# A change to a kernel

A Trainium2 kernel in Tile. Each change is traced through the code before it is run; then its result is given, and at the end why.

## The inputs

From the reference program:

~~~python
D_MODEL = 1024
BATCH = 1
SEQ = 256
DEPTH = 2
GDN_HEADS = D_MODEL // 256
GDN_DK = 128
GDN_DV = 128
GDN_CONV = 4
GDN_CHUNK = 64
MOBA_HEADS = D_MODEL // 128
MOBA_DH = 64
MOBA_BLOCK = 256
MOBA_TOPK = 3
MOBA_QCHUNK = 32
ROPE_DIMS = MOBA_DH // 4
ROPE_THETA = 500000.0
GDN_QK_W = GDN_HEADS * GDN_DK
GDN_V_W = GDN_HEADS * GDN_DV
MOBA_W = MOBA_HEADS * MOBA_DH
D_MIX = GDN_V_W + MOBA_W
IN_SPLITS = (GDN_QK_W, GDN_QK_W, GDN_V_W, GDN_HEADS, GDN_HEADS, GDN_V_W, MOBA_W, MOBA_W, MOBA_W)
N_IN = sum(IN_SPLITS)
D_FF = 256 * ((8 * D_MODEL // 3 + 255) // 256)
FFN_CONV = 3
DEEPNORM_ALPHA = (2 * DEPTH) ** 0.25
DEEPNORM_BETA = (8 * DEPTH) ** -0.25
LN_EPS = 1e-5
NORM_EPS = 1e-6
GRID_W = 64
CTX_LEN = 256
N_MIXERS = 2
RET_HEADS = 4
RET_QK_DIM = D_MODEL // RET_HEADS
RET_V_DIM = 2 * D_MODEL // RET_HEADS
RET_CHUNK = 128
NAT_HEAD_DIM = 32
NAT_HEADS = D_MODEL // NAT_HEAD_DIM
NAT_WIN_ROWS = 8
NAT_WIN_COLS = 16
MLP_HIDDEN = 4 * D_MODEL
ROPE_BASE = 10000.0
def setup_inputs(seed=0):
    out = dict(first_inputs(seed))
    for name, value in second_inputs(seed + 1).items():
        if name != "x":
            out[name + "_2"] = value
    return out
def setup_inputs(seed=0):
    import zlib
    import numpy as np
    out = dict(_drawn_inputs(seed))
    spreads = {}
    factors = {'gdn_norm_g': 8.0, 'ffn_conv_b': 8.0, 'ada_b_2': 3.209, 'nat_rpb_2': 64.0}
    for name, (base, spread) in spreads.items():
        noise = np.random.default_rng([zlib.crc32(name.encode()), seed]).standard_normal(out[name].shape)
        drawn = base * np.exp(spread * noise) if base else spread * noise
        out[name] = jnp.asarray(drawn.astype(out[name].dtype))
    for name, factor in factors.items():
        out[name] = (out[name] * factor).astype(out[name].dtype)
    return out
~~~

## The kernel

This version passes the check below. Parts that the changes do not touch are left out, as marked.

~~~python
from contextlib import ExitStack
import itertools
import numpy as np
import concourse.bass as bass
import concourse.tile as tile
from concourse import mybir
F32 = mybir.dt.float32
F32R = mybir.dt.float32r
AF = mybir.ActivationFunctionType
ALU = mybir.AluOpType
PSUM = bass.MemoryType.PSUM
P = 128
T = 256
D = 1024
KT = 8
FF = 2816
ALPHA = 4.0 ** 0.25
NEG = -1.0e30
ZF = True
ORDER = "0aq1bkfv"
def f32(t):
    return t.bitcast(F32)
class K:
    def __init__(self, ctx, tc, a):
        self.ctx, self.tc, self.nc, self.a = ctx, tc, tc.nc, a
        self.uid = 0
        self.cp = ctx.enter_context(tc.tile_pool(name="cp", bufs=1))
        self.wbufs = 5
        self.wp = ctx.enter_context(tc.tile_pool(name="wp", bufs=self.wbufs))
        self.xp = ctx.enter_context(tc.tile_pool(name="xp", bufs=1))
        self.lp = ctx.enter_context(tc.tile_pool(name="lp", bufs=1))
        self.pp = ctx.enter_context(tc.tile_pool(name="pp", bufs=1, space=PSUM))
        self.route("A")
        self.todo, self.loaded, self.units, self.every, self.ada_pool = [], [], 0, 6, None
        self.rows = []
        self.pre, self.early, self.between = [], [], []
        self.act_set, self.act_load, self.act_group = None, None, []
    def act(self, out, src, func, **kw):
        tc = self.tc
        name = "silu_and_others" if func == AF.Silu else "natural_log_exp_and_others"
        order = mybir.DependencyInfo(mybir.DependencyClass.NoSync, mybir.DependencyReason.DATA)
        if name != self.act_set:
            load = self.nc.scalar.preload_act_table_set(name).ins
            for i in self.act_group:
                tc.add_manual_dep(load, i.name, order, reason="table")
            self.act_set, self.act_load, self.act_group = name, load, []
        i = self.nc.scalar.activation(out, src, func, **kw).ins
        tc.add_manual_dep(i, self.act_load.name, order, reason="table")
        self.act_group.append(i)
    def pace(self):
        self.units += 1
        if self.units > 4 and self.pre:
            self.pre.pop(0)()
        if self.ada_pool and self.units % self.every == 0:
            if len(self.loaded) == 4:
                self.loaded.pop(0)()
            if self.todo:
                self.todo.pop(0)()
        if self.rows:
            self.rows.pop(0)()
    def fill(self):
        while self.loaded:
            self.loaded.pop(0)()
    def nm(self, s):
        self.uid += 1
        return f"{s}_{self.uid}"
    def const(self, name, shape, pool=None):
        t = (pool or self.cp).tile(list(shape), F32, name=self.nm(name), tag=name)
        self.pre.append(lambda: self.nc.sync.dma_start(t, self.a[name]))
        return t
    def bank(self, tag):
        return self.pp.tile([P, 512], F32, name=self.nm("ps" + tag), tag=tag, bufs=dict(A=2, B=3, M=2, D=1)[tag])
    def route(self, tags):
        self.turns = itertools.cycle(tags)
    def psa(self):
        return self.bank(next(self.turns))
    def psb(self):
        return self.bank("B")
    def psm(self):
        return self.bank("M")
    def wunit(self, src, k, c):
        nc, wp = self.nc, self.wp
        n = k * c
        self.pace()
        cut = 2 if self.early else 1
        raw = self.early.pop(0) if self.early else self.load(src, k, n)
        v = lambda t: t[:, :n].rearrange("p (k c) -> p k c", k=k)
        h = wp.tile([P, 1024], F32R, name=self.nm("wh"), tag="wh", bufs=self.wbufs)
        l = wp.tile([P, 1024], F32R, name=self.nm("wl"), tag="wl", bufs=self.wbufs)
        for i in range(cut):
            s = slice(n // cut * i, n // cut * (i + 1))
            self.split(h[:, s], l[:, s], raw[:, s])
        return v(h), v(l)
    def load(self, src, k, n):
        raw = self.wp.tile([P, 1024], F32, name=self.nm("wr"), tag="wr", bufs=4)
        self.nc.sync.dma_start(raw[:, :n].rearrange("p (k c) -> p k c", k=k), src)
        return raw
    def split(self, h, l, src):
        self.nc.scalar.activation(h, src, AF.Copy)
        self.nc.vector.tensor_tensor(l, src, f32(h), op=ALU.subtract)
    def mm_cm(self, tiles, xh, xl, ks, first=True, last=True):
        mm = self.nc.tensor.matmul
        nk = len(ks)
        for i in range(nk + 1):
            if i < nk:
                for wh, wl, ps, s, e in tiles:
                    mm(ps, wh(ks[i][0]), xh(ks[i][1]), start=first and s and i == 0, stop=False)
                    mm(ps, wl(ks[i][0]), xh(ks[i][1]), start=False, stop=False)
            if i > 0:
                for wh, wl, ps, s, e in tiles:
                    mm(ps, wh(ks[i - 1][0]), xl(ks[i - 1][1]), start=False, stop=last and e and i == nk)
    def gemm(self, groups, nk, xh, xl, w0=0, apart=False):
        for k0 in range(0, nk, 4):
            kk = min(4, nk - k0)
            tiles = []
            for w, c0, outs in groups:
                m = len(outs)
                src = w[(w0 + k0) * P:(w0 + k0 + kk) * P, c0:c0 + m * P].rearrange("(k p) c -> p k c", p=P)
                h, l = self.wunit(src, kk, m * P)
                for i, (ps, s, e) in enumerate(outs):
                    tiles.append((lambda k, h=h, i=i: h[:, k, i * P:(i + 1) * P],
                                  lambda k, l=l, i=i: l[:, k, i * P:(i + 1) * P], ps, s, e))
            fl = dict(first=k0 == 0, last=k0 + kk == nk)
            ks = [(k, k0 + k) for k in range(kk)]
            if apart and fl["last"]:
                for t in tiles:
                    self.mm_cm([t], xh, xl, ks, **fl)
            else:
                self.mm_cm(tiles, xh, xl, ks, **fl)
    def banks(self, m, ntok):
        outs = []
        per = 512 // ntok
        for i in range(m):
            if i % per == 0:
                b = self.psa()
            outs.append((b[:, (i % per) * ntok:(i % per + 1) * ntok], i % per == 0, i % per == per - 1 or i == m - 1))
        return outs
    def proj_cm(self, w, col0, ntiles, xh, xl, consume, ntok=T, nk=KT, w0=0):
        for j in range(0, ntiles, 2):
            outs = self.banks(2, ntok)
            self.gemm([(w, col0 + j * P, outs)], nk, xh, xl, w0=w0, apart=j + 2 == ntiles)
            for i in range(2):
                consume(j + i, outs[i][0])
    def proj_parts(self, w, cols, xh, xl, parts, nk=KT, w0=0):
        units = {}
        for c0 in cols:
            for k0 in range(0, nk, 4):
                src = w[(w0 + k0) * P:(w0 + k0 + 4) * P, c0:c0 + 2 * P].rearrange("(k p) c -> p k c", p=P)
                units[c0, k0] = self.wunit(src, 4, 2 * P)
        for sl, consume, after in parts:
            for n, c0 in enumerate(cols):
                if n == 1 and self.between:
                    self.between.pop(0)()
                outs = self.banks(2, T)
                for k0 in range(0, nk, 4):
                    h, l = units[c0, k0]
                    tiles = [(lambda k, i=i: h[:, k, i * P:(i + 1) * P], lambda k, i=i: l[:, k, i * P:(i + 1) * P], *outs[i])
                             for i in range(2)]
                    self.mm_cm(tiles, lambda k: xh(k)[:, sl], lambda k: xl(k)[:, sl], [(k, k0 + k) for k in range(4)],
                               first=k0 == 0, last=k0 + 4 == nk)
                for i in range(2):
                    consume(c0 // P + i, outs[i][0])
            if after:
                after()
    def proj_tm(self, w, col0, xh, xl, consume, tts):
        mm = self.nc.tensor.matmul
        ps = [self.psa() for i in range(len(tts))]
        def part(u, h, l, i0, i1):
            for i in range(i0, i1):
                ts = slice(tts[i] * P, (tts[i] + 1) * P)
                for k in range(2):
                    kk = 2 * u + k
                    mm(ps[i], xh[:, kk, ts], h[:, k], start=kk == 0, stop=False)
                    mm(ps[i], xh[:, kk, ts], l[:, k], start=False, stop=False)
                    mm(ps[i], xl[:, kk, ts], h[:, k], start=False, stop=kk == KT - 1)
        n = len(tts) // 2 if self.between else len(tts)
        units = []
# ... lines 178 to 187 left out
    def proj_tm2(self, w, col0, xh, xl, consume):
        mm = self.nc.tensor.matmul
        units = [self.wunit(w[k0 * P:(k0 + 4) * P, col0:col0 + 256].rearrange("(k p) c -> p k c", p=P), 4, 256) for k0 in (0, 4)]
        def half(i):
            ps = self.psa()
            for k in range(KT):
                h, l = units[k // 4]
                for t in range(2):
                    o = ps[:, T * t:T * t + T]
                    ts = slice((2 * i + t) * P, (2 * i + t + 1) * P)
                    mm(o, xh[:, k, ts], h[:, k % 4], start=k == 0 and t == 0, stop=False)
                    mm(o, xh[:, k, ts], l[:, k % 4], start=False, stop=False)
                    mm(o, xl[:, k, ts], h[:, k % 4], start=False, stop=k == KT - 1 and t == 1)
            for t in range(2):
                consume(2 * i + t, ps[:, T * t:T * t + T])
        return half
    def ln_begin(self, s):
        pool = self.l2 if s else self.lp
        r1 = pool.tile([P, T], F32, name=self.nm("r1"), tag="r1" + s)
        r2 = pool.tile([P, T], F32, name=self.nm("r2"), tag="r2" + s)
        return [r1, r2, None]
    def ln_add(self, st, r, n):
# ... lines 210 to 215 left out
        sq = self.lp.tile([P, T], F32, name=self.nm("sq"), tag="sq", bufs=3)
# ... lines 217 to 222 left out
    def ln_stats(self, st, scale_ones, eps, keep):
        nc = self.nc
        ps = self.psb()
# ... lines 226 to 228 left out
        rstd = self.lp.tile([P, T], F32, name=self.nm("rstd"), tag="rstd")
        m2 = self.lp.tile([P, T], F32, name=self.nm("m2"), tag="sq", bufs=3)
        nc.scalar.activation(m2, mean, AF.Square)
        if keep:
            m = self.lp.tile([P, T], F32, name=self.nm("mean"), tag="sq", bufs=3)
# ... lines 234 to 238 left out
    def rsqrt(self, out, src, eps):
        nc = self.nc
        self.act(out, src, AF.Ln, bias=eps)
        self.act(out, out, AF.Exp, scale=-0.5)
    def consts1(self):
        self.ident = self.const("ident", (P, P))
        self.ut = self.const("ut", (P, P))
        self.ones = self.cp.tile([P, P], F32, name="ones")
        self.nc.vector.memset(self.ones, 1.0)
        self.onesd = self.cp.tile([P, P], F32, name="onesd")
        self.onesv = self.cp.tile([P, P], F32, name="onesv")
        self.nc.vector.memset(self.onesd, 1.0 / D)
        self.nc.vector.memset(self.onesv, 1.0 / P)
        self.eps5 = self.cp.tile([P, 1], F32, name="eps5")
        self.eps6 = self.cp.tile([P, 1], F32, name="eps6")
        self.nc.vector.memset(self.eps5, 1e-5)
        self.nc.vector.memset(self.eps6, 1e-6)
    def ada_begin(self):
        nc, a = self.nc, self.a
        cc = self.const("cc", (P, 2 * KT))
        self.pk2 = self.const("pk2", (P, 72))
        self.adab = self.const("adab", (P, 96))
        self.sc32 = self.cp.tile([P, KT, 32], F32, name="sc32")
        nc.vector.memset(self.sc32, 0.0)
        self.mod = self.cp.tile([P, 2, 2, 48], F32, name="mod")
        def begin():
            self.act(self.sc32[:, :, 0:2], cc.rearrange("p (k m) -> p k m", m=2), AF.Silu)
        self.pre.append(begin)
        self.todo = [lambda g=g, k=k: self.ada_load(0, g, k) for g in range(3) for k in range(KT)]
    def ada_rows(self, pool):
        nc, V = self.nc, self.nc.vector
        sc = pool.tile([P, 2, D], F32, name="scb")
        def begin():
            nc.sync.dma_start(sc, self.a["ccb"])
            self.act(sc, sc, AF.Silu)
        def row(j):
            raw = pool.tile([P, D], F32, name=self.nm("at"), tag="at", bufs=3)
            nc.sync.dma_start(raw, self.a["ada_t1"][j * P:(j + 1) * P])
            for m in range(2):
                pr = pool.tile([P, D], F32, name=self.nm("apr"), tag="apr")
                V.tensor_tensor_reduce(out=pr, in0=raw, in1=sc[:, m], scale=1.0, scalar=0.0,
                                       op0=ALU.mult, op1=ALU.add, accum_out=self.mod[:, 1, m, j:j + 1])
        def end():
            for m in range(2):
                V.tensor_tensor(self.mod[:, 1, m], self.mod[:, 1, m], self.adab[:, 48:96], op=ALU.add)
            for q in (8, 32):
                V.tensor_scalar(self.mod[:, 1, :, q:q + 8], self.mod[:, 1, :, q:q + 8], 1.0, None, op0=ALU.add)
        self.rows = [lambda: None] * 8 + [begin] + [lambda j=j: row(j) for j in range(48)] + [end]
    def ada_load(self, i, g, k):
        raws = []
        for q in range(2):
            raw = self.ada_pool.tile([P, 1024], F32, name=self.nm("ar"), tag="ar", bufs=8)
            c0 = g * 2048 + q * 1024
            self.nc.sync.dma_start(raw, self.a["ada_w"][k * P:(k + 1) * P, c0:c0 + 1024])
            raws.append(raw)
        self.loaded.append(lambda: self.ada_step(i, g, k, raws))
    def ada_step(self, i, g, k, raws):
        nc = self.nc
        if k == 0:
            self.ada_ps = self.bank("D")
        for jj in range(4):
            raw = raws[jj // 2][:, 512 * (jj % 2):512 * (jj % 2) + 512]
            nc.tensor.matmul(self.ada_ps[32 * jj:32 * jj + 32], self.sc32[:, k], raw, start=k == 0, stop=k == KT - 1)
        if k == KT - 1:
            rows = raws[0][:, :512]
            nc.scalar.activation(rows, self.ada_ps, AF.Copy)
            pt = self.bank("D")
            for b in range(4):
                nc.tensor.transpose(pt[:, b * P:(b + 1) * P], rows[:, b * P:(b + 1) * P], self.ident)
            v = pt.rearrange("p (b j m) -> p b j m", b=4, j=4)
            for m in range(2):
                ab = self.adab[:, 48 * i + 16 * g:48 * i + 16 * g + 16].rearrange("p (j b) -> p b j", j=4)
# ... lines 311 to 315 left out
    def mods(self, i, m):
        return [self.mod[:, i, m, 8 * q:8 * q + 8] for q in range(6)]
    def block1(self, stop):
        nc, tc, a = self.nc, self.tc, self.a
        self.x2 = self.xp.tile([P, KT, 2 * T], F32, name="x2")
        self.xh2 = self.xp.tile([P, KT, 2 * T], F32R, name="xh2")
        self.xl2 = self.xp.tile([P, KT, 2 * T], F32R, name="xl2")
        self.x, self.xh, self.xl = (t[:, :, T:] for t in (self.x2, self.xh2, self.xl2))
        def xpart(k):
            nc.sync.dma_start(self.x[:, k:k + 2], a["xT"][k * P:(k + 2) * P].rearrange("(k p) t -> p k t", p=P))
            self.split(self.xh[:, k:k + 2], self.xl[:, k:k + 2], self.x[:, k:k + 2])
        for k in (0, 4):
            xpart(k)
            raw = self.wp.tile([P, 1024], F32, name=self.nm("wr"), tag="wr", bufs=4)
# ... lines 330 to 334 left out
        with ExitStack() as es:
            self.c1 = es.enter_context(tc.tile_pool(name="c1", bufs=1))
# ... lines 337 to 344 left out
    def hybrid(self, L, final):
        nc, tc, a = self.nc, self.tc, self.a
        pk = self.c1.tile([P, 265], F32, name=self.nm("pk"), tag="pk")
# ... lines 348 to 352 left out
        with tc.tile_pool(name=self.nm("mx"), bufs=1) as mp:
            self.mixer(L, mp)
        with tc.tile_pool(name=self.nm("aw"), bufs=1) as self.ada_pool:
            self.out_proj(L)
            with tc.tile_pool(name=self.nm("ff"), bufs=1) as fp:
                self.ffn(L, fp, final)
        self.ada_pool = None
    def mixer(self, L, mp):
# ... lines 361 to 363 left out
        t_ = lambda shape, name, **kw: mp.tile(list(shape), F32, name=self.nm(name), tag=name, **kw)
        t2 = lambda name: mp.tile([P, 4, P], F32, name=self.nm(name), tag="t2", bufs=5)
        t1 = lambda name: mp.tile([P, T], F32, name=self.nm(name), tag="t1", bufs=6)
        V, S, G, PE = nc.vector, nc.scalar, nc.gpsimd, nc.tensor
        self.route("A")
        mixh, mixl = self.xh2[:, :, :T], self.xl2[:, :, :T]
        X = (lambda k: xh[:, k, :], lambda k: xl[:, k, :])
        M = (lambda k: mixh[:, k, :], lambda k: mixl[:, k, :])
        qk = mp.tile([P, 4, 2, T], F32, name=self.nm("qk"), tag="b8")
        vT = mp.tile([P, 4, T], F32, name=self.nm("vT"), tag="a4")
        def conv(n, ps):
            cw = pk["cw"][:, n, :]
            y = t1("cy")
            S.activation(y, ps, AF.Copy, scale=cw[:, 3:4])
            for j in (2, 1, 0):
                s = 3 - j
                V.scalar_tensor_tensor(y[:, s:], ps[:, :T - s], cw[:, j:j + 1], y[:, s:], op0=ALU.mult, op1=ALU.add)
            dst = qk[:, n, 0] if n < 4 else qk[:, n - 4, 1] if n < 8 else vT[:, n - 8]
            self.act(dst, y, AF.Silu)
# ... lines 383 to 386 left out
        def gates():
            self.proj_cm(w, 1544, 4, *X, lambda n, ps: self.act(zT[:, n], ps, AF.Silu))
        if ZF: gates()
        wab = t_((P, KT, 8), "wab")
        nc.sync.dma_start(wab, a["wab"][L])
        wabh = mp.tile([P, KT, 8], F32R, name=self.nm("wabh"), tag="wabh")
        wabl = mp.tile([P, KT, 8], F32R, name=self.nm("wabl"), tag="wabl")
# ... lines 394 to 398 left out
        S.activation(lg, pab[:8, :T], AF.Copy)
        pt = self.psb()
        for c in range(2):
            PE.transpose(pt[:, c * 8:c * 8 + 8], lg[:, c * P:(c + 1) * P], self.ident[:8, :8])
        ptv = pt[:, :16].rearrange("p (c m) -> p c m", m=8)
        sp = t_((P, 2, 4), "sp")
        e1 = t_((P, 2, 4), "e1")
# ... lines 406 to 448 left out
        DT = [t2("DT") for c in range(2)]
        ATT = [t_((P, 4, P), f"ATT{c}") for c in range(2)]
        INV, ITC, ac = [[t_((P, 4, 32), f"{n}{c}") for c in range(2)] for n in ("INV", "ITC", "ac")]
        LO = [t_((P, 4, 64), f"LO{c}") for c in range(2)]
        blocks = [slice(32 * b, 32 * b + 32) for b in range(4)]
        INT = [t_((P, 4, P), f"INT{c}") for c in range(2)]
# ... lines 455 to 459 left out
        def amask(c, s):
            am = t_((P, 4, 32), "am", bufs=4)
            (V if s < 2 else G).tensor_tensor(am, ac[c], c1["mts"][:, s:s + 1, :].broadcast_to([P, 4, 32]), op=ALU.mult)
            return am
# ... lines 464 to 467 left out
        v4 = lambda ps: ps[:, :P].rearrange("p (h t) -> p h t", h=4)
        def prepare(c):
            ts = slice(c * P, (c + 1) * P)
            gb, bb = self.psb(), self.psb()
            for h in range(4):
                PE.matmul(gb[:, h * P:(h + 1) * P], gg[:, c, h:h + 1].broadcast_to([P, P]), self.ut, start=True, stop=True)
                PE.matmul(bb[:, h * P:(h + 1) * P], beta[:, c, h:h + 1].broadcast_to([P, P]), self.ident, start=True, stop=True)
            if c == 1:
                self.act(qde, v3(gb), AF.Exp)
                V.tensor_tensor(qde, qde, qk[:, :, 0, ts], op=ALU.mult)
            for h in range(4):
                V.scalar_tensor_tensor(DT[c][:, h], gb[:, h * P:(h + 1) * P], gc[:, c, h:h + 1], c1["dmask"], op0=ALU.subtract, op1=ALU.add)
            self.act(DT[c], DT[c], AF.Exp)
            kb = t2("kb")
            V.tensor_tensor(kb, v3(bb), qk[:, :, 1, ts], op=ALU.mult)
            p1, p2, p3, p4 = self.psb(), self.psb(), self.psb(), self.psb()
            for h in range(4):
                hs = slice(h * P, (h + 1) * P)
                PE.matmul(p1[:, hs], qk[:, h, 1, ts], kb[:, h], start=True, stop=True)
                PE.matmul(p2[:, hs], qk[:, h, 1, ts], qk[:, h, 0, ts], start=True, stop=True)
            V.tensor_tensor(at[c], v3(p1), DT[c], op=ALU.mult)
            V.tensor_tensor(ATT[c], v3(p2), DT[c], op=ALU.mult)
            for h in range(4):
                hs = slice(h * P, (h + 1) * P)
                PE.transpose(p3[:, hs], qk[:, h, 1, ts], self.ident)
                PE.transpose(p4[:, hs], vT[:, h, ts], self.ident)
            for h in range(4):
                hs = slice(h * P, (h + 1) * P)
                if c == 0:
                    V.tensor_scalar(kde[:, h], p3[:, hs], kds[:, h:h + 1], None, op0=ALU.mult)
                else:
                    V.tensor_scalar(kbe[:, h], p3[:, hs], bege[:, h:h + 1], None, op0=ALU.mult)
                V.tensor_scalar(vb[c][:, h], p4[:, hs], beta[:, c, h:h + 1], None, op0=ALU.mult)
            for b in blocks:
                S.activation(ac[c][b], at[c][b, :, b], AF.Copy)
            V.tensor_tensor(ITC[c], c1["mts"][:, 5:6, :].broadcast_to([P, 4, 32]), amask(c, 0), op=ALU.subtract)
            V.transpose(INV[c].rearrange("p h t -> p (h t)"), ITC[c].rearrange("p h t -> p (h t)"))
        def each(ps, lhsT, rhs, pairs=tuple((b, b) for b in blocks)):
            for h in range(4):
                for k, m in pairs:
                    PE.matmul(ps[m, 32 * h:32 * h + 32], lhsT(k, m, h), rhs[k, h], start=True, stop=True)
        b0, b1, b2, b3 = blocks
        lo, up = slice(0, 64), slice(64, P)
        def inverse(c):
            for s in range(1, 5):
                pz, px = self.psb(), self.psb()
                am = amask(c, s)
                each(pz, lambda k, m, h: am[k, h], INV[c])
                zs = t_((P, 4, 32), "zs", bufs=2)
                S.activation(zs, v4(pz), AF.Copy)
                each(px, lambda k, m, h: ITC[c][k, h], zs)
                V.tensor_tensor(INV[c], INV[c], v4(px), op=ALU.subtract)
                V.transpose(ITC[c].rearrange("p h t -> p (h t)"), INV[c].rearrange("p h t -> p (h t)"))
            pz, px, pq = self.psb(), self.psb(), self.psb()
            each(pz, lambda k, m, h: at[c][k, h, m], INV[c], ((b0, b1), (b2, b3)))
            zs = t_((P, 4, 32), "zs", bufs=2)
            for b in (b1, b3):
                S.activation(zs[b], v4(pz)[b], AF.Copy)
            each(px, lambda k, m, h: zs[k, h], ITC[c], ((b1, b0), (b3, b2)))
            each(pq, lambda k, m, h: ITC[c][k, h], zs, ((b1, b1),))
            for i, b in enumerate(blocks):
                V.tensor_copy(INT[c][b, :, b], ITC[c][b])
                if i < 2:
                    V.tensor_copy(LO[c][b, :, b], INV[c][b])
            S.activation(LO[c][b1, :, b0], v4(pq)[b1], AF.Copy, scale=-1.0)
            for k, m in ((b0, b1), (b2, b3)):
                S.activation(INT[c][k, :, m], v4(px)[k], AF.Copy, scale=-1.0)
            pz, px = self.psb(), self.psb()
            zs = t_((P, 4, 64), "zs6", bufs=2)
            for h in range(4):
                PE.matmul(pz[up, 64 * h:64 * h + 64], at[c][lo, h, up], LO[c][lo, h, :], start=True, stop=True)
            S.activation(zs[up], pz[up, :T].rearrange("p (h t) -> p h t", h=4), AF.Copy)
            for h in range(4):
                PE.matmul(px[lo, 64 * h:64 * h + 64], zs[up, h], INT[c][up, h, up], start=True, stop=True)
            S.activation(INT[c][lo, :, up], px[lo, :T].rearrange("p (h t) -> p h t", h=4), AF.Copy, scale=-1.0)
        def finish(c, po):
            ts = slice(c * P, (c + 1) * P)
            o = t_((P, 4, P), f"at{c}")
            S.activation(o, v3(po), AF.Copy)
            sq = t2("sqo")
            S.activation(sq, o, AF.Square)
            pn = self.psb()
            PE.matmul(pn, self.onesv, sq.rearrange("p h t -> p (h t)"), start=True, stop=True)
            rn = t2("rno")
            self.rsqrt(rn, v3(pn), self.eps6)
            V.scalar_tensor_tensor(o, o, pk["ng"], rn, op0=ALU.mult, op1=ALU.mult)
            V.tensor_tensor(o, o, zT[:, :, ts], op=ALU.mult)
            self.split(mixh[:, 0:4, ts], mixl[:, 0:4, ts], o)
        def first():
            inverse(0)
            pu = self.psb()
            for h in range(4):
                PE.matmul(pu[:, h * P:(h + 1) * P], INT[0][:, h], vb[0][:, h], start=True, stop=True)
            u0 = t2("u0")
            V.tensor_copy(u0, v3(pu))
            pS, po0 = self.psb(), self.psb()
            for h in range(4):
                hs = slice(h * P, (h + 1) * P)
                PE.matmul(pS[:, hs], kde[:, h], u0[:, h], start=True, stop=True)
                PE.matmul(po0[:, hs], u0[:, h], ATT[0][:, h], start=True, stop=True)
            st = t2("st")
            V.tensor_copy(st, v3(pS))
            return st, po0
        def second(st):
            inverse(1)
            pw = self.psb()
            for h in range(4):
                PE.matmul(pw[:, h * P:(h + 1) * P], kbe[:, h], INT[1][:, h], start=True, stop=True)
            nw = t2("nw")
            S.activation(nw, v3(pw), AF.Copy, scale=-1.0)
            pv, po1 = self.psb(), self.psb()
            for h in range(4):
                hs = slice(h * P, (h + 1) * P)
                PE.matmul(pv[:, hs], INT[1][:, h], vb[1][:, h], start=True, stop=False)
                PE.matmul(pv[:, hs], nw[:, h], st[:, h], start=False, stop=True)
            vn = t2("vn")
            V.tensor_copy(vn, v3(pv))
            for h in range(4):
                hs = slice(h * P, (h + 1) * P)
                PE.matmul(po1[:, hs], st[:, h], qde[:, h], start=True, stop=False)
                PE.matmul(po1[:, hs], vn[:, h], ATT[1][:, h], start=False, stop=True)
            finish(1, po1)
        qr, kr = self.x2[:, 0:4, :T], self.x2[:, 4:8, :T]
        vm = t_((P, 2, 512), "vm")
        def rope(dst):
            def f(n, ps):
                d = dst[:, n]
                S.activation(d, ps, AF.Copy)
                pr = self.psm()
                PE.matmul(pr[:, :T], c1["roper"], d, start=True, stop=True)
                tm = t1("rt")
                V.tensor_tensor(tm, pr[:, :T], c1["ropes"], op=ALU.mult)
                G.tensor_tensor(d, d, c1["ropec"], op=ALU.mult)
                V.tensor_tensor(d, d, tm, op=ALU.add)
            return f
        for o in ORDER:
            if o == "0": prepare(0)
            elif o == "1": prepare(1)
            elif o == "a": st, po0 = first()
            elif o == "f": finish(0, po0)
            elif o == "b": second(st)
            elif o == "z": gates()
            elif o == "q": self.proj_cm(w, 2056, 4, *X, rope(qr))
            elif o == "k": self.proj_cm(w, 2568, 4, *X, rope(kr))
            elif o == "v": self.proj_tm(w, 3080, xh, xl, lambda t, ps: S.activation(vm[:, t], ps, AF.Copy), (0, 1))
        live = {}
        parts = ((0, P), (P, T))
        def scores(h):
            j, i = divmod(h, 2)
            hp = slice(64 * i, 64 * i + 64)
            ps = self.psm()
            PE.matmul(ps[:, 0:P], qr[hp, j, 0:P], kr[hp, j, 0:P], start=True, stop=True)
            PE.matmul(ps[:, P:P + T], qr[hp, j, P:T], kr[hp, j, :], start=True, stop=True)
            sc = t_((P, 384), "sc", bufs=2)
            mx = t_((P, 2), "mx", bufs=2)
            sm = t_((P, 2), "sm", bufs=2)
            for t, (o, n) in enumerate(parts):
                V.tensor_tensor_reduce(out=sc[:, o:o + n], in0=ps[:, o:o + n], in1=c1["cmask"][:, T - n:],
                                       scale=1.0, scalar=3.0 * NEG, op0=ALU.add, op1=ALU.max, accum_out=mx[:, t:t + 1])
            V.tensor_scalar(mx, mx, -0.125, None, op0=ALU.mult)
            for t, (o, n) in enumerate(parts):
                self.act(sc[:, o:o + n], sc[:, o:o + n], AF.Exp, bias=mx[:, t:t + 1], scale=0.125, accum_out=sm[:, t:t + 1])
            V.reciprocal(sm, sm)
            for t, (o, n) in enumerate(parts):
                V.tensor_scalar(sc[:, o:o + n], sc[:, o:o + n], sm[:, t:t + 1], None, op0=ALU.mult)
            live[h] = sc
        def turn(h):
            j, i = divmod(h, 2)
            sc = live[h]
            pt = self.psm()
            for b in range(3):
                PE.transpose(pt[:, b * P:(b + 1) * P], sc[:, b * P:(b + 1) * P], self.ident)
            pT = t_((P, 384), "pT", bufs=2)
            S.activation(pT, pt[:, :384], AF.Copy)
            live[h] = pT
            if i == 0:
                return
            po = self.psm()
            for i in range(2):
                hp = slice(64 * i, 64 * i + 64)
                vc = slice(j * P + 64 * i, j * P + 64 * i + 64)
                pT = live[2 * j + i]
                PE.matmul(po[hp, 0:P], vm[:, 0, vc], pT[:, 0:P], start=True, stop=True)
                PE.matmul(po[hp, P:T], vm[:, 0, vc], pT[:, P:2 * P], start=True, stop=False)
                PE.matmul(po[hp, P:T], vm[:, 1, vc], pT[:, 2 * P:3 * P], start=False, stop=True)
            self.split(mixh[:, 4 + j], mixl[:, 4 + j], po[:, :T])
        scores(0)
        for h in range(8):
            if h < 7:
                scores(h + 1)
            turn(h)
    def halves(self, w, first, xh, xl, cols, done):
        o = {}
        def half(i, js):
            for j in js:
                if j not in o:
                    o[j] = self.banks(2, T)
                src = w[i * 512:i * 512 + 512, 256 * j:256 * j + 256].rearrange("(k p) c -> p k c", p=P)
                h, l = self.wunit(src, 4, 2 * P)
                tiles = [(lambda k, t=t: h[:, k, t * P:(t + 1) * P], lambda k, t=t: l[:, k, t * P:(t + 1) * P], *o[j][t]) for t in range(2)]
                for ts in (tiles[:1], tiles[1:]) if i != first and j == 3 else (tiles,):
                    self.mm_cm(ts, xh, xl, [(k, 4 * i + k) for k in range(4)], first=i == first, last=i != first)
                if i != first:
                    for t in range(2):
                        done(2 * j + t, o[j][t][0])
        half(first, range(cols))
        def rest():
            half(1 - first, range(cols))
            for j in range(cols, 4):
                half(first, (j,))
                half(1 - first, (j,))
        return rest
    def out_proj(self, L):
        V, pk = self.nc.vector, self.pk
        mixh, mixl = self.xh2[:, :, :T], self.xl2[:, :, :T]
        st_ = self.ln_begin("")
        def done(n, ps):
            V.scalar_tensor_tensor(self.x[:, n], self.x[:, n], ALPHA, ps, op0=ALU.mult, op1=ALU.add)
            self.ln_add(st_, self.x[:, n], n)
        self.route("AM")
        self.halves(self.a["w_out"][L], 1, lambda k: mixh[:, k], lambda k: mixl[:, k], 4, done)()
        self.ln_finish(st_, self.x, self.emit_plain(pk["g1"], pk["b1"]))
    def ln_finish(self, st_, x, emit, last=False):
        nc = self.nc
        mean, rstd = self.ln_stats(st_, self.onesd, self.eps5, last)
        self.fill()
        for n in range(KT):
            (nc.gpsimd if last and n > 4 else nc.vector).tensor_tensor(x[:, n], x[:, n], mean, op=ALU.subtract)
            nc.vector.tensor_tensor(x[:, n], x[:, n], rstd, op=ALU.mult)
            emit(n, x[:, n])
    def emit_plain(self, g, b):
        nc = self.nc
        def f(n, x):
            i = nc.scalar.activation(self.xh[:, n], x, AF.Identity, scale=g[:, n:n + 1], bias=b[:, n:n + 1])
            self.act_group.append(i.ins)
            nc.scalar.activation(x, x, AF.Identity, scale=g[:, n:n + 1], bias=b[:, n:n + 1])
            nc.vector.tensor_tensor(self.xl[:, n], x, f32(self.xh[:, n]), op=ALU.subtract)
        return f
    def emit_mod(self, g, b, sh, sc, xh, xl, keep=True):
        nc = self.nc
        c_ = lambda name: self.lp.tile([P, KT], F32, name=self.nm(name), tag="mc", bufs=12)
        gs, bs, ga, ba = sc, sh, None, None
        if g is not None:
            gs, bs, ga, ba = c_("gs"), c_("bs"), c_("ga"), c_("ba")
            nc.vector.tensor_tensor(gs, g, sc, op=ALU.mult)
            nc.vector.tensor_tensor(bs, b, sc, op=ALU.mult)
            nc.vector.tensor_tensor(bs, bs, sh, op=ALU.add)
            nc.vector.tensor_scalar(ga, g, ALPHA, None, op0=ALU.mult)
            nc.vector.tensor_scalar(ba, b, ALPHA, None, op0=ALU.mult)
        def f(n, x):
            m = self.lp.tile([P, T], F32, name=self.nm("md"), tag="sq", bufs=3)
            i = nc.scalar.activation(xh[:, n], x, AF.Identity, scale=gs[:, n:n + 1], bias=bs[:, n:n + 1])
            self.act_group.append(i.ins)
            nc.scalar.activation(m, x, AF.Identity, scale=gs[:, n:n + 1], bias=bs[:, n:n + 1])
            nc.vector.tensor_tensor(xl[:, n], m, f32(xh[:, n]), op=ALU.subtract)
            if keep:
                if g is not None:
                    nc.gpsimd.tensor_scalar(x, x, ga[:, n:n + 1], ba[:, n:n + 1], op0=ALU.mult, op1=ALU.add)
                else:
                    nc.gpsimd.tensor_scalar(x, x, ALPHA, None, op0=ALU.mult)
        return f
    def emit_last(self, g, b):
        def f(n, x):
            if n in (4, 7):
                (self.nc.gpsimd if n == 4 else self.nc.vector).tensor_scalar(x, x, g[:, n:n + 1], b[:, n:n + 1], op0=ALU.mult, op1=ALU.add)
            else:
                self.nc.scalar.activation(x, x, AF.Identity, scale=g[:, n:n + 1], bias=b[:, n:n + 1])
            if n % 2:
                self.nc.sync.dma_start(self.out[(n - 1) * P:(n + 1) * P].rearrange("(k p) t -> p k t", p=P), self.x[:, n - 1:n + 1])
        return f
    def context(self):
        em = self.emit_mod(None, None, *self.mods(0, 1)[:2], self.xh2[:, :, :T], self.xl2[:, :, :T])
        self.nc.sync.dma_start(self.x2[:, :, :T], self.a["ctxT"].rearrange("(k p) t -> p k t", p=P))
        for n in range(KT):
            em(n, self.x2[:, n, :T])
    def ffn(self, L, fp, final):
        nc, a, pk = self.nc, self.a, self.pk
        V, S = nc.vector, nc.scalar
        w = a["w_up"][L]
        hh = fp.tile([P, 22, T], F32R, name=self.nm("hh"), tag="hh")
        hl = fp.tile([P, 22, T], F32R, name=self.nm("hl"), tag="hl")
        t_ = lambda shape, name, **kw: fp.tile(list(shape), F32, name=self.nm(name), tag=name, **kw)
        X = (lambda k: self.xh[:, k], lambda k: self.xl[:, k])
        self.route("ABMABMB")
        for j in range(0, 22, 2):
            if L == 1 and j == 10 and not final:
                self.context()
            o = [self.banks(2, T) for _ in range(2)]
            self.gemm([(w, half * FF + j * P, o[half]) for half in range(2)], KT, *X)
            for i in range(2):
                y = []
                for half in range(2):
                    n = half * 22 + j + i
                    ps = o[half][i][0]
                    yt = t_((P, T), f"fy{half}", bufs=2)
                    S.activation(yt, ps, AF.Identity, scale=pk["fw"][:, n, 2:3], bias=pk["fb"][:, n:n + 1])
                    for jj in (1, 0):
                        s = 2 - jj
                        V.scalar_tensor_tensor(yt[:, s:], ps[:, :T - s], pk["fw"][:, n, jj:jj + 1], yt[:, s:], op0=ALU.mult, op1=ALU.add)
                    y.append(yt)
                self.act(y[0], y[0], AF.Silu)
                V.tensor_tensor(y[0], y[0], y[1], op=ALU.mult)
                self.split(hh[:, j + i], hl[:, j + i], y[0])
        w = a["w_down"][L]
        st_ = self.ln_begin("")
        def resid(n, ps):
            V.scalar_tensor_tensor(self.x[:, n], self.x[:, n], ALPHA, ps, op0=ALU.mult, op1=ALU.add)
            self.ln_add(st_, self.x[:, n], n)
        self.proj_cm(w, 0, KT, lambda k: hh[:, k], lambda k: hl[:, k], resid, nk=22)
        gb = pk["g2"], pk["b2"]
        self.ln_finish(st_, self.x, self.emit_plain(*gb) if L == 0 else self.emit_last(*gb) if final
                       else self.emit_mod(*gb, *self.mods(0, 0)[:2], self.xh, self.xl))
    def lnp(self, i, j):
        o = 32 * i + 16 * j
        return self.pk2[:, o:o + 8], self.pk2[:, o + 8:o + 16]
    def add_resid(self, streams, n, ps, last):
        for sl, g, st in streams:
            x = self.x2[:, n, sl]
            o = 0 if ps.shape[-1] == T else sl.start
            self.nc.vector.scalar_tensor_tensor(x, ps[:, o:o + T], g[:, n:n + 1], x, op0=ALU.mult, op1=ALU.add)
            if last:
                self.ln_add(st, x, n)
    def block2(self):
        nc, tc, a = self.nc, self.tc, self.a
        C, Lt = slice(0, T), slice(T, 2 * T)
        v2 = lambda sl: (self.xh2[:, :, sl], self.xl2[:, :, sl])
        assert not self.todo and not self.loaded
        self.l2 = self.ctx.enter_context(tc.tile_pool(name="l2", bufs=1))
        st = [(C, self.mods(0, 1)[2], self.ln_begin("c")), (Lt, self.mods(0, 0)[2], self.ln_begin(""))]
        after = [lambda m=m, sl=sl, s=s: self.ln_finish(s, self.x2[:, :, sl], self.emit_mod(*self.lnp(0, 0), *self.mods(0, m)[3:5], *v2(sl)))
                 for m, (sl, _, s) in ((1, st[0]), (0, st[1]))]
        with tc.tile_pool(name="rw", bufs=1) as rw:
            self.retention(rw, st, [after[0], None])
        st = [(C, self.mods(0, 1)[5], self.ln_begin("c")), (Lt, self.mods(0, 0)[5], self.ln_begin(""))]
        with tc.tile_pool(name="m0", bufs=1) as mp:
# ... lines 803 to 810 left out
        with tc.tile_pool(name="nt", bufs=1) as np_:
# ... lines 812 to 814 left out
        with tc.tile_pool(name="m1", bufs=1) as mp:
            self.mlp(mp, 1, st)
        self.ln_finish(st[0][2], self.x2[:, :, Lt], self.emit_last(*self.lnp(1, 1)), last=True)
    def retention(self, rw, streams, after):
        nc, a = self.nc, self.a
        V, S, G, PE = nc.vector, nc.scalar, nc.gpsimd, nc.tensor
        w_ = lambda shape, name: rw.tile(list(shape), F32, name=self.nm(name), tag=name)
        X = (lambda k: self.xh2[:, k], lambda k: self.xl2[:, k])
# ... lines 823 to 825 left out
        onesv = rw.tile([P, P], F32R, name="ones512")
# ... lines 827 to 831 left out
        with self.tc.tile_pool(name="rt", bufs=1) as rp:
            self.ret_heads(rp, w, X, rope, onesv, wd, lg, streams, after)
    def ret_heads(self, rp, w, X, rope, onesv, wd, lg, streams, after):
        nc, a = self.nc, self.a
        V, S, G, PE = nc.vector, nc.scalar, nc.gpsimd, nc.tensor
        t_ = lambda shape, name, **kw: rp.tile(list(shape), F32, name=self.nm(name), tag=name, **kw)
        r_ = lambda shape, name, **kw: rp.tile(list(shape), F32R, name=self.nm(name), tag=name, **kw)
        def roped(dh, dl):
            def f(n, ps):
                d, tm = t_((P, 512), "rd", bufs=2), t_((P, T), "rtm", bufs=2)
                S.activation(d[:, :T], ps[:, :T], AF.Copy)
                V.tensor_tensor(d[:, T:], ps[:, T:], rope[:, 2 * n], op=ALU.mult)
                V.tensor_tensor(tm[:64], ps[64:, T:], rope[64:, 2 * n + 1], op=ALU.mult)
                V.tensor_tensor(tm[64:], ps[:64, T:], rope[:64, 2 * n + 1], op=ALU.mult)
                V.tensor_tensor(d[:, T:], d[:, T:], tm, op=ALU.add)
                self.split(dh[:, n], dl[:, n], d)
            return f
        dm = t_((P, 4, 512), "o").rearrange("p a b -> p (a b)")[:, 0:5 * 384].rearrange("p (a b) -> p a b", a=5)
        nc.gpsimd.dma_start(dm, a["rdist"])
        def decays(h):
            f, b = lg[:, h:h + 1], lg[:, 4 + h:5 + h]
            e0, e1, e2 = (t_((P, 512), s)[:, :384] for s in ("r1", "r2", "rstd"))
            V.tensor_scalar(e0, dm[:, 0], f, None, op0=ALU.mult)
            V.scalar_tensor_tensor(e0, dm[:, 1], b, e0, op0=ALU.mult, op1=ALU.add)
            self.act(e0, e0, AF.Exp)
            V.tensor_tensor(wd[:, h, 0], e0, dm[:, 2], op=ALU.mult)
            self.act(e1, dm[:, 3], AF.Exp, scale=f)
            self.act(e2, dm[:, 4], AF.Exp, scale=b)
            V.tensor_tensor(wd[:, h, 1], e1, e2, op=ALU.add)
            V.tensor_scalar(wd[:, h, 1], wd[:, h, 1], 1.0 / 16, None, op0=ALU.mult)
        def mm3(ps, pairs, first, last):
            for i, (ah, al, bh, bl) in enumerate(pairs):
                PE.matmul(ps, ah, bh, start=first and i == 0, stop=False)
                PE.matmul(ps, al, bh, start=False, stop=False)
                PE.matmul(ps, ah, bl, start=False, stop=last and i == len(pairs) - 1)
        self.route("AM")
        for h in range(4):
# ... lines 869 to 911 left out
            for ps, r in ((mean, r1), (p2, r2)):
                rh, rl = r_((P, 512), "sh", bufs=4), r_((P, 512), "sl", bufs=4)
                self.split(rh, rl, r)
                PE.matmul(ps, onesv, rh, start=True, stop=False)
                PE.matmul(ps, onesv, rl, start=False, stop=True)
            rstd, m2 = t_((P, 512), "rstd"), t_((P, 512), "rd", bufs=2)
            S.activation(m2, mean, AF.Square)
# ... lines 919 to 921 left out
            def gate(n, ps):
                sg = t_((P, 512), "sc", bufs=2)
                self.act(sg, ps, AF.Silu)
                V.tensor_tensor(o[:, n], o[:, n], mean, op=ALU.subtract)
                V.tensor_tensor(o[:, n], o[:, n], rstd, op=ALU.mult)
                V.tensor_tensor(o[:, n], o[:, n], sg, op=ALU.mult)
                self.split(oh[:, n], ol[:, n], o[:, n])
            self.proj_cm(w, 4096 + 512 * h, 4, *X, gate, ntok=512)
            O = (lambda k: oh[:, k], lambda k: ol[:, k])
            if h < 3:
                self.proj_cm(a["ret_w_o"], 0, KT, *O, lambda n, ps: self.add_resid(streams, n, ps, False), ntok=512, nk=4, w0=4 * h)
            else:
                self.proj_parts(a["ret_w_o"], range(0, D, 2 * P), *O,
                                [(st[0], lambda n, ps, st=st: self.add_resid([st], n, ps, True), after[x]) for x, st in enumerate(streams)],
                                nk=4, w0=4 * h)
    def mlp(self, mp, i, streams, after=None):
# ... lines 938 to 941 left out
        X = (lambda k: self.xh2[:, k, off:], lambda k: self.xl2[:, k, off:])
        for c in range(4):
            hh = mp.tile([P, 8, ntok], F32R, name=self.nm("hh"), tag="hh")
            hl = mp.tile([P, 8, ntok], F32R, name=self.nm("hl"), tag="hl")
            def act(n, ps):
                y = mp.tile([P, ntok], F32, name=self.nm("y"), tag="y", bufs=3)
                nc.scalar.activation(y, ps, AF.Relu)
                nc.scalar.activation(hh[:, n], y, AF.Square)
                nc.scalar.activation(y, y, AF.Square)
                nc.vector.tensor_tensor(hl[:, n], y, f32(hh[:, n]), op=ALU.subtract)
            if c == 0 and len(streams) == 2:
                def part(o):
                    def f(n, ps):
                        z = slice(o, o + T)
                        y = mp.tile([P, ntok], F32, name=self.nm("y"), tag="y", bufs=3)[:, :T]
                        nc.scalar.activation(y, ps, AF.Relu)
                        nc.scalar.activation(hh[:, n, z], y, AF.Square)
                        nc.scalar.activation(y, y, AF.Square)
                        nc.vector.tensor_tensor(hl[:, n, z], y, f32(hh[:, n, z]), op=ALU.subtract)
                    return f
# ... lines 962 to 965 left out
            H = (lambda k: hh[:, k], lambda k: hl[:, k])
            if c == 3 and len(streams) == 2:
                self.proj_cm(a["mlp_w2"][i], 0, KT, *H, lambda n, ps: self.add_resid(streams, n, ps, False), ntok=ntok, nk=4, w0=24)
                self.proj_parts(a["mlp_w2"][i], range(0, D, 2 * P), lambda k: hh[:, 4 + k], lambda k: hl[:, 4 + k],
                                [(st[0], lambda n, ps, st=st: self.add_resid([st], n, ps, True), after[x]) for x, st in enumerate(streams)],
# ... lines 971 to 973 left out
    def neighbours(self, rp, streams):
        nc, a = self.nc, self.a
        V, S, G, PE = nc.vector, nc.scalar, nc.gpsimd, nc.tensor
        t_ = lambda shape, name, **kw: rp.tile(list(shape), F32, name=self.nm(name), tag=name, **kw)
        r_ = lambda shape, name, **kw: rp.tile(list(shape), F32R, name=self.nm(name), tag=name, **kw)
# ... lines 979 to 988 left out
        def project(j, step):
            if step == 0:
                A, B = stacks[j] = r_((P, 2, 768), "pA"), r_((P, 2, 768), "pB")
                X = (lambda k: self.xh2[:, k], lambda k: self.xl2[:, k])
                if j == 0:
                    def getk(o):
                        return lambda n, ps: self.split(A[:, n - KT, o:o + T], B[:, n - KT, o:o + T], ps)
# ... lines 996 to 998 left out
            elif step == 1:
                A, B = stacks[j]
                def getq(n, ps):
                    S.activation(A[:, n, qs], ps, AF.Copy, scale=scale)
                    V.scalar_tensor_tensor(B[:, n, qs], ps, scale, f32(A[:, n, qs]), op0=ALU.mult, op1=ALU.subtract)
# ... lines 1004 to 1019 left out
        def scores(j, n, i, t):
            h = 4 * (j + n) + i
            b = bias[h % nb]
            if t == 0:
                G.dma_start(b[:, 256:640], a["nbias"][h])
            st = stacks[j][i]
            ps = self.psb()
            PE.matmul(ps, st[0:96, n, t * P:(t + 1) * P], st[0:96, n, ks], start=True, stop=True)
            sc = t_((P, 512), "sc", bufs=4)
            mx = t_((P, 2), "mx", bufs=6)
            v2 = lambda z: z.rearrange("p (a b) -> p a b", a=2)
            bb = v2(b)[:, :, 0:T] if t == 0 else v2(b[:, 0:512])
            V.tensor_tensor_reduce(out=v2(sc), in0=v2(ps), in1=bb, scale=1.0, scalar=3.0 * NEG,
                                   op0=ALU.add, op1=ALU.max, accum_out=mx[:, 0:1])
            V.tensor_scalar(mx[:, 0:1], mx[:, 0:1], -1.0, None, op0=ALU.mult)
            self.act(sc, sc, AF.Exp, bias=mx[:, 0:1], accum_out=mx[:, 1:2])
            V.reciprocal(mx[:, 1:2], mx[:, 1:2])
            V.tensor_scalar(sc, sc, mx[:, 1:2], None, op0=ALU.mult)
            live[j, n, i, t] = sc
        def turn(j, n, i, t):
            sc = live.pop((j, n, i, t))
            if t == 0:
                q = (4 * (j + n) + i) % 5
                live[j, n, i] = self.x2[:, 4 * q - 12:4 * q - 8, :T] if q > 2 else t_((P, 4, T), "pT", bufs=3)
            pT = live[j, n, i]
            pt = self.psm()
            for kt in range(4):
                PE.transpose(pt[:, kt * P:(kt + 1) * P], sc[:, kt * P:(kt + 1) * P], self.ident)
            S.activation(pT[:, :, t * P:(t + 1) * P], pt.rearrange("p (k q) -> p k q", k=4), AF.Copy)
            if i == 3 and t == 1:
                po = self.psb()
                for kt in range(4):
                    for ii in range(4):
                        c = 32 * (4 * n + ii)
                        PE.matmul(po[32 * ii:32 * ii + 32, :T], vs[j][:, kt, c:c + 32], live[j, n, ii][:, kt], start=kt == 0, stop=kt == 3)
                self.split(oh[:, j + n], ol[:, j + n], po[:, :T])
        items = [(j, n, i, t) for j in range(0, KT, 2) for n in range(2) for i in range(4) for t in range(2)]
        ahead, at = 3, (1, 4, 10)
# ... lines 1058 to 1077 left out
def chan(v, n):
    return np.ascontiguousarray(np.asarray(v).reshape(n, P).T)
def constants():
# ... lines 1081 to 1088 left out
    for s in range(5):
        b = 1 << s
        m = (j[:, None] // b == j[None, :] // b + 1) & ((j[:, None] // b) % 2 == 1)
        mts[:, s, :] = np.tile(m.T, (4, 1))
    mts[:, 5] = np.tile(np.eye(32), (4, 1))
# ... lines 1094 to 1113 left out
    for n, pos in enumerate((t // 64, t % 64)):
        ang = (pos.astype(f)[None, :] * inv[:, None]).astype(f).astype(np.float64)
        r2[:, 2 * n] = np.tile(np.cos(ang), (2, 1))
# ... lines 1117 to 1159 left out
def tile_kernel(tc, a, out, stop=None):
    with ExitStack() as ctx:
        k = K(ctx, tc, a)
        k.out = out
        k.consts1()
        k.block1(stop)
        if stop != 1:
            k.block2()
def kernel(**inputs):
    import concourse.bacc as _bacc
    from concourse.bass_utils import run_bass_kernel_spmd as _run
    arrays = {f"in_{n}_dram": v for n, v in layout(inputs).items()}
    nc = _bacc.Bacc("TRN2", target_bir_lowering=False, num_devices=1)
    a = {n[3:-5]: nc.dram_tensor(n, v.shape, mybir.dt.from_np(v.dtype), kind="ExternalInput").ap()
         for n, v in arrays.items()}
    out = nc.dram_tensor("out_0_dram", (D, T), F32, kind="ExternalOutput").ap()
    with tile.TileContext(nc) as tc:
        tile_kernel(tc, a, out)
    r = _run(nc, [arrays], core_ids=[0])
    return np.ascontiguousarray(r.results[0]["out_0_dram"].T)[None]
~~~

## The check

Each version is built for the chip and then run in the instruction-level simulator with its race detector on. The run must end, and the outputs must be finite and agree with the reference within bounds. A version can fail by a data race, a semaphore race, a deadlock, NaN or inf, wrong values, a read of memory that it has not written, or a refusal by the build. The simulator fills memory that was never written with NaN and refuses most reads of bytes that still belong to an earlier tile. Tile gives a tile its slot at its first write; tiles of one tag take their slots in the order in which the code first writes them, while other ready work may be reordered; a deadlock over slots is found when the kernel is built.

## Change 1, to the kernel above

~~~diff
--- before.py
+++ after.py
@@ -16,8 +16,8 @@
 FF = 2816
 ALPHA = 4.0 ** 0.25
 NEG = -1.0e30
-ZF = True
-ORDER = "0aq1bkfv"
+ZF = False
+ORDER = "01aqkbzfv"
 def f32(t):
     return t.bitcast(F32)
 class K:
~~~

### Trace

1. The diff, one hunk.
- `ZF = False`: `if ZF: gates()` no longer runs before `wab`; the writes of `zT` move.
- `ORDER = "01aqkbzfv"`: `prepare(1)` moves before `first()`, `k` before `second`, and `gates()` runs after `second(st)` and before `finish(0, po0)`. Touched: `zT`, tag `t2` (bufs=5), tags `at0`/`at1`, PSUM tags B (3), A (2), M (2), and `wr`/`wh`/`wl`.

2. Who writes `zT` before its first read? The printed writer is `self.act(zT[:, n], ps, AF.Silu)` in `gates`. The printed reader is `V.tensor_tensor(o, o, zT[:, :, ts], op=ALU.mult)` in `finish`. `finish(0, po0)` at "f" follows "z", so that read is covered. But `second` ends in `finish(1, po1)`, and "b" stands before "z". That call reads `zT[:, :, 128:256]` before `gates()` has been traced. Tile tracks dependencies from the access history in trace order, so the gate writes become later writers that follow this read. The allocation of `zT` lies in lines left out (361-363 or 383-386); no printed line gives it an earlier write. If the kernel runs, "b" reads unwritten bytes on every schedule.

3. Does the build get that far? Tag B has 3 slots; a tile takes a slot at its first write, in code order, and frees it after its last reader. Sequence:
- `prepare(0)`: gb, bb, p1, p2, p3, p4. gb is read into `DT[0]`, bb into `kb`; both free without later B tiles. p3, p4 are read into `kde` and `vb[0]`.
- `prepare(1)`: the same six, read into `qde`, `DT[1]`, `kb`, `at[1]`, `ATT[1]`, `kbe`, `vb[1]`.
- `first()`: pz/px pairs for s=1..4, then pz, px, pq (3 live, pz frees after the `zs[b]` copies), pz, px, pu, pS, po0. po0 stays held until "f".
- `second`: two slots remain. In `inverse(1)`, pz is copied to `zs` before px and pq need it, so px and pq fit. pw frees after `nw`; pv and po1 take two; pv frees after `vn`; pn of `finish(1)` takes that slot.
po0 was held across `second` in the old order too, and the count above closes with two free slots. "z" uses `psa()` under `route("A")`, not B.

4. Tag `t2`, 5 slots, in first-write order. New: DT0, kb0, DT1, kb1, u0, st, nw, vn, sqo, rno, sqo, rno, plus any `t2` tiles among the omitted `qde`, `kde`, `kbe`, `vb`, `at` (lines 455-467 are left out). DT0 and kb0 have their last readers inside `prepare(0)` (`ATT[0]`, p1), DT1 and kb1 inside `prepare(1)`. With printed tiles only: u0 takes the fifth slot or a freed one, st is held until po1, nw, vn, sqo, rno come and go; at most st, nw, vn are live together, 3 of 5. If `qde` and `kbe` are `t2` tiles, they are now live through `first()`: qde, kbe, kde, u0, st make 5 at the worst. kde and u0 free after pS and po0; then qde, kbe, st, nw, vn: kbe frees after pw. That still fits, though narrowly. The printed lines show no cycle.

5. Tags `at0`/`at1`: `o = t_((P, 4, P), f"at{c}")` needs `at[c]` released; its last reader is in `inverse(c)`, which precedes `finish(c)` in both calls. `am` (bufs=4): `amask(0,0)`, `amask(1,0)` are each read at once into `ITC[c]`; later ones each feed one `each(pz, ...)`. No slot waits on a later instruction.

6. "k" before "b": `rope(kr)` writes `self.x2[:, 4:8, :T]` with A, M and `t1` tiles, each read inside the same callback. Its readers are in `scores`, after the loop. `finish` writes `mixh[:, 0:4, ts]`, columns `:T` of `xh2`, while `gates` reads X, which by `self.xh = t[:, :, T:]` should be columns `T:`; the two do not overlap.

7. Table order in `act`: manual edges follow trace order: Ln/Exp of `finish(1)`, then the Silu load, the gates, then the load for `finish(0)`. The unwritten read is on VectorE and precedes the gate writes; all edges point backwards in trace, so no cycle arises. `pace()` pops `self.pre` from unit 5 on; the conv projection in omitted lines supplies weight units before the constants are read, and how many remain then cannot be counted from printed lines.

8. Weighing. No deadlock follows from the printed slot counts. The certain fault is the read of `zT[:, :, 128:256]` in `finish(1, po1)`, reached through "b" before "z". `zT` has no slot or written bytes at that point, so the access is expected to be flagged as a read of unwritten memory or of an earlier tile's bytes, ahead of NaN spreading into `mixh`. A build refusal of a tile read before any write is possible but not shown. Forecast: failure by the unwritten read.

Verdict before the run: it reads memory that it has not written, or goes out of bounds (chance of passing: 3 in 100).

### Result

The version read memory that it had not written, or went out of bounds.

~~~text
RuntimeError: Attempt to read data for sbuf tensor zT_70_572 (id: 78) accessed memory that's uninitialized
~~~

## Trying a fix

Step 2 holds: the uninitialized tensor `zT_70_572` in the message is the `zT` that `finish(1, po1)` reads inside "b" before "z". A repair must run `gates()` before both `finish` calls; swapping the two letters does so and keeps `ZF = False`.

~~~diff
--- before.py
+++ after.py
@@ -18,5 +18,5 @@
 NEG = -1.0e30
 ZF = False
-ORDER = "01aqkbzfv"
+ORDER = "01aqkzbfv"
 def f32(t):
     return t.bitcast(F32)
~~~

With "z" before "b", `gates()` writes all four tiles of `zT` before `finish(1, po1)` and `finish(0, po0)` read it. It takes tag A banks, while `po0` holds only one of three B banks. The failing version was built with `prepare(1)` already early, so its slot counts closed, and the swap adds no tile. The Silu table load now precedes both rsqrt calls. A slip in left-out lines, or wrong values hidden so far, is the remaining risk. Chance of passing: 91 in 100.

The patched version passed the check.

The run confirms that the unwritten read is gone and that the new order builds and agrees with the reference in the simulator; the patched version was not run on a chip. The patch cures the fault. It gives up "z" after "b", so `gates()` no longer follows `second(st)`. Taking `finish(1, po1)` out of `second` and calling it after "z" would be another place to mend; that was not run.

## Why change 1 failed

The rule that decides is the order in which the code writes: a read takes its dependency only from writes traced before it. Tile builds its edges from the access history, so a later writer can only be made to wait for the read; it cannot supply its bytes.

The same nested read stands in the original kernel. There `if ZF: gates()` ran ahead of the `ORDER` loop and protected it.

The result on a chip would be wrong too (not run): tokens 128 to 255 of `o` would be multiplied by leftover SBUF bytes in place of the Silu gate and split into `mixh` and `mixl`.

The trace in hindsight. Step 2 decided it and holds. One detail is false: step 4 calls lines 455-467 left out, but only 455-459 and 464-467 are, and `amask` is printed between them. Step 5 assumed that the omitted `at[c]` carries the tag `at0`/`at1`. Step 4 rested on left-out lines for the tags of `qde`, `kde`, `kbe`; step 6 assumed the omitted binding of `xh` in `mixer`; step 7 left the `self.pre` count open. The results settle several doubts. The failing version built and ran up to its error, so no slot deadlock on B, `t2`, `at0`/`at1` or `am` was found at build time, and the build did not refuse a read before a write (step 8). The omitted lines give `zT` no earlier write covering the read. The patched version passed with `prepare(1)` and "k" still early, so the check found no second fault in those moves.

To carry over. When an order string or flag moves the producer of a tile, follow every call in the new order into its nested calls, as `second` into `finish(1, po1)`, and confirm the write is traced before the first read.
